# A change to a kernel

A Trainium2 kernel in raw Bass. Each change is traced through the code before it is run; then its result is given, and at the end why.

## The inputs

From the reference program:

~~~python
D_MODEL = 2048
BATCH = 1
SEQ = 512
DEPTH = 1
DEC_BATCH = 8
DEC_SEQ = 4
PAST_LEN = 1024
PAGE_SIZE = 128
N_META = 16
HEAD_DIM = 64
ATTN_WIDTH = D_MODEL // 2
N_HEADS = ATTN_WIDTH // HEAD_DIM
N_KV_HEADS = 2
GROUP = N_HEADS // N_KV_HEADS
KV_WIDTH = N_KV_HEADS * HEAD_DIM
WINDOW = 128
BLOCK = WINDOW
CONV_CH = D_MODEL - ATTN_WIDTH
CONV_WIDTH = 31
MIX_WIDTH = ATTN_WIDTH + CONV_CH
IN_COLS = ATTN_WIDTH + 2 * KV_WIDTH + 2 * CONV_CH
D_FF = 5504
FFN_CONV_WIDTH = 3
LN_EPS = 1e-5
ALPHA = (2 * DEPTH) ** 0.25
BETA = (8 * DEPTH) ** -0.25
kernel_name = 'hymba_conformer_swa_sink_convffn_step'
_drawn_inputs = setup_inputs
def setup_inputs(seed: int = 0) -> dict:
    key = jax.random.key(seed)
    ks = jax.random.split(key, 24)
    def nrm(k, shape, scale):
        return jax.random.normal(k, shape, jnp.float32) * scale
    return {
        'x_prompt': nrm(ks[0], (BATCH, SEQ, D_MODEL), 1.0),
        'x_sample': nrm(ks[1], (DEC_BATCH, DEC_SEQ, D_MODEL), 1.0),
        'state_attn_k': nrm(ks[2], (DEPTH, DEC_BATCH, WINDOW, N_KV_HEADS, HEAD_DIM), 1.0),
        'state_attn_v': nrm(ks[3], (DEPTH, DEC_BATCH, WINDOW, N_KV_HEADS, HEAD_DIM), 1.0),
        'state_conv': nrm(ks[4], (DEPTH, DEC_BATCH, CONV_WIDTH - 1, CONV_CH), 0.5),
        'state_ffn_conv': nrm(ks[5], (DEPTH, DEC_BATCH, FFN_CONV_WIDTH - 1, 2 * D_FF), 1.0),
        'meta_tokens': nrm(ks[6], (N_META, D_MODEL), 1.0),
        'w_in': nrm(ks[7], (DEPTH, D_MODEL, IN_COLS), D_MODEL ** -0.5),
        'b_in': nrm(ks[8], (DEPTH, IN_COLS), 0.02),
        'attn_sinks': nrm(ks[9], (DEPTH, N_HEADS), 1.0),
        'conv_w': nrm(ks[10], (DEPTH, CONV_WIDTH, CONV_CH), CONV_WIDTH ** -0.5),
        'conv_b': nrm(ks[11], (DEPTH, CONV_CH), 0.02),
        'conv_ln_g': 1.0 + nrm(ks[12], (DEPTH, CONV_CH), 0.02),
        'conv_ln_b': nrm(ks[13], (DEPTH, CONV_CH), 0.02),
        'w_out': nrm(ks[14], (DEPTH, MIX_WIDTH, D_MODEL), MIX_WIDTH ** -0.5 * BETA),
        'b_out': nrm(ks[15], (DEPTH, D_MODEL), 0.02),
        'ln1_g': 1.0 + nrm(ks[16], (DEPTH, D_MODEL), 0.02),
        'ln1_b': nrm(ks[17], (DEPTH, D_MODEL), 0.02),
        'ffn_w_up': nrm(ks[18], (DEPTH, D_MODEL, 2 * D_FF), D_MODEL ** -0.5),
        'ffn_conv_w': nrm(ks[19], (DEPTH, FFN_CONV_WIDTH, 2 * D_FF), FFN_CONV_WIDTH ** -0.5),
        'ffn_conv_b': nrm(ks[20], (DEPTH, 2 * D_FF), 0.02),
        'ffn_w_down': nrm(ks[21], (DEPTH, D_FF, D_MODEL), D_FF ** -0.5 * BETA),
        'ln2_g': 1.0 + nrm(ks[22], (DEPTH, D_MODEL), 0.02),
        'ln2_b': nrm(ks[23], (DEPTH, D_MODEL), 0.02),
    }
def setup_inputs(seed=0):
    import zlib
    import numpy as np
    out = dict(_drawn_inputs(seed))
    spreads = {}
    factors = {'b_in': 2.712,
     'attn_sinks': 8.0,
     'conv_b': 6.563,
     'conv_ln_g': 8.0,
     'conv_ln_b': 8.0,
     'b_out': 3.197,
     'ln1_g': 2.787,
     'ln1_b': 2.713,
     'ffn_conv_b': 6.999,
     'ln2_g': 2.828,
     'ln2_b': 2.878}
    for name, (base, spread) in spreads.items():
        noise = np.random.default_rng([zlib.crc32(name.encode()), seed]).standard_normal(out[name].shape)
        drawn = base * np.exp(spread * noise) if base else spread * noise
        out[name] = __import__('jax').numpy.asarray(drawn.astype(out[name].dtype))
    for name, factor in factors.items():
        out[name] = (out[name] * factor).astype(out[name].dtype)
    return out
~~~

## The kernel

This version passes the check below. Parts that the changes do not touch are left out, as marked.

~~~python
from contextlib import ExitStack, contextmanager
import numpy as np
import concourse.bass as bass
from concourse import mybir
F32 = mybir.dt.float32
F32R = mybir.dt.float32r
BF16 = mybir.dt.bfloat16
ALU = mybir.AluOpType
ACT = mybir.ActivationFunctionType
AX = mybir.AxisListType
P = 128
D_MODEL = 2048
SEQ, N_META = 512, 16
# ... lines 14 to 16 left out
TOK = N_PROMPT + N_SAMPLE
HALF = TOK // 2
REST = N_PROMPT - HALF
FTAPS = 3
D0 = N_META
U0 = D0 - (FTAPS - 1)
W0 = U0 - U0 % 4
# ... lines 24 to 27 left out
W_TOK, D_TOK = TOK - W0, TOK - D0
# ... lines 29 to 38 left out
FT = D_FF // P
# ... lines 40 to 43 left out
X_PART = 2
# ... lines 45 to 51 left out
OUT_A = OUT0 + KT
UP0 = OUT_A + 2 * KT
N_PROD = 7
N_UP = N_PROD * FT
SLOTS = 3
HT = W_TOK // 2
# ... lines 58 to 69 left out
HD = (D0 + TOK) // 2 - D0
BANK_OF = (4, 5, 6, 5, 4, 5, 6)
# ... lines 72 to 78 stand in the diff
ALL_COMB = KT + 5 * GROUPS
T_AT = {2: 1, 3: 2, 1: 3, 5: 4}
# ... lines 81 to 95 left out
H_COLS = H_PROMPT + DEC_B * H_SEQ
H_OUT = H_COLS - (FTAPS - 1)
H_FIRST = W0 + HT - U0
H_MID = N_PROMPT - (W0 + HT)
KEYS_S = WINDOW + N_SAMPLE
XS = 4 * KEYS_S
# ... lines 102 to 104 left out
QUARTER = D_TOK // 4
Q_MEAN, Q_SQUARE, RSTD_BANK = 4, 6, 2
C_QUARTER = W_TOK // 4
# ... lines 108 to 125 left out
def build(nc, dram):
    ctx = ExitStack()
    with ctx:
        base = (nc.sbuf_base + 63) // 64 * 64
        big = KT * TOK * 4
        def at(name, shape, dtype, offset):
            assert offset % 32 == 0 and offset + int(np.prod(shape[1:])) * 4 // (2 if dtype == BF16 else 1) \
                <= nc.sbuf_usable_end - base, name
            return nc.alloc_sbuf_tensor_at(name, shape, dtype, offset=base + offset)
# ... lines 135 to 143 left out
        r1, r2 = 0, 2 * big
# ... lines 145 to 156 left out
        early = Region(r2 + big // 2, r2 + big)
# ... lines 158 to 184 left out
        left = Region(keep.at, nc.sbuf_usable_end - base)
# ... lines 186 to 196 left out
        w_hi3 = at("w_hi3", [P, 1024], F32R, r2 + big)
        w_lo3 = at("w_lo3", [P, 1024], F32R, r2 + big + 4096)
        xn = at("xn", [P, 2, TOK], F32, left.at)
        down_start = left.at
# ... lines 201 to 212 stand in the diff
        d_s3 = [down_at("d_s3", [P, PAIRS * P]), None]
        first_raw = [at(f"first_raw{i}", [P, F_TILES * P], F32, down_at.at + i * F_TILES * P * 4) for i in range(3)]
# ... lines 215 to 221 left out
        ln = Region(4 * big, comb_end)
        ln_shift1 = ln("ln_shift1", [P, TOK])
# ... lines 224 to 229 stand in the diff
        sq2 = at("sq2", [P, 2, TOK], F32, spare_slots(1))
        ln_rstd2 = at("ln_rstd2", [P, TOK], F32, spare_slots(2, 1))
        ln_mu2 = at("ln_mu2", [P, TOK], F32, spare_slots(2, 2))
        ln_sum2 = at("ln_sum2", [P, TOK], F32, spare_slots(3))
        f_hi = at("f_hi", [P, 8, 2 * HT], F32R, big + POS[0] * 64 * HT)[:, PAIRS:, :]
        f_lo = at("f_lo", [P, 8, 2 * HT], F32R, big + POS[1] * 64 * HT)[:, PAIRS:, :]
        f_raw = at("f_raw", [P, 8, 2 * HT], F32, big + POS[1] * 64 * HT)[:, PAIRS:, :]
# ... lines 237 to 240 left out
        ff = Region(r1, big)
        raw_a22 = ff("raw_a22", [P, 1024])
        u_two = ff("u_two", [P, HT])
        u_three = ff("u_three", [P, HT])
        assert ff.at <= 4 * TOK * 4
        raw_a12 = ff("raw_a12", [P, 1024])
        hbuf = ff("hbuf", [P, 2, H_COLS])
# ... lines 248 to 252 left out
        acc = ctx.enter_context(nc.psum_tensor("acc", [P, 4, 2, 512], F32))
# ... lines 254 to 269 left out
        def bank(b, c0=0, c1=HT):
            return acc[:, b // 2, b % 2, c0:c1]
        def whi(n):
            return w_hi[:, n % SLOTS, :] if n % SLOTS < 2 else w_hi2[:, :]
        def wlo(n):
            return w_lo[:, n % SLOTS, :] if n % SLOTS < 2 else w_lo2[:, :]
# ... lines 276 to 299 left out
        first_half, second_half = slice(W0, W0 + HT), slice(W0 + HT, TOK)
# ... lines 301 to 303 left out
        def out_hi(i):
            return w_hi[:, i % 3, :] if i % 3 < 2 else w_hi3[:, :]
        def out_lo(i):
            return w_lo[:, i % 3, :] if i % 3 < 2 else w_lo3[:, :]
# ... lines 308 to 314 stand in the diff
        def group_rows(g, t, h):
# ... lines 316 to 320 left out
        def twice(b):
            return bank(b).unsqueeze(1).broadcast_to([P, 2, HT])
        def prod_comb(j, k, b):
            return comb[:, POS[j], k, b, :]
        def sem(name):
            return ctx.enter_context(nc.semaphore(name))
        x_loaded = [sem(f"x_loaded{i}") for i in range(KT // X_PART)]
# ... lines 328 to 333 left out
        hi_ready, lo_ready, half_used = sem("hi_ready"), sem("lo_ready"), sem("half_used")
# ... lines 335 to 346 left out
        a11_in, s1_in, s3_in, a12_in, a22_in = sem("a11_in"), sem("s1_in"), sem("s3_in"), sem("a12_in"), sem("a22_in")
        s1_summed, s3_summed, s2_made, s4_made, s2_loaded, s2_first, s4_first = sem("s1_summed"), sem("s3_summed"), sem("s2_made"), sem("s4_made"), sem("s2_loaded"), sem("s2_first"), sem("s4_first")
        up_hi, up_lo, up_used = sem("up_hi"), sem("up_lo"), sem("up_used")
        x1_ready, x1_early, x1_spilled, comb_hi, comb_ready, t_made = sem("x1_ready"), sem("x1_early"), sem("x1_spilled"), sem("comb_hi"), sem("comb_ready"), sem("t_made")
        p1_copied, u2_made, u3_made = sem("p1_copied"), sem("u2_made"), sem("u3_made")
        c11_made, c12_made, c21_made, c22_made = sem("c11_made"), sem("c12_made"), sem("c21_made"), sem("c22_made")
# ... lines 353 to 371 left out
        def _(sp):
# ... lines 373 to 406 left out
            def quarter(f, q):
                return dram["w_up"][bass.ds(f * 4 + q, 1)].rearrange("a p c -> (a p) c")
            def load_a11(f):
                sp.dma_start(raw_a11[:, :], quarter(f, 0)).then_inc(a11_in, 16)
            def load_s1(f):
                sp.dma_start(sum_1[:, :], quarter(f, 2)).then_inc(s1_in, 16)
            def load_s3(f):
                sp.dma_start(sum_3[:, :], quarter(f, 0)).then_inc(s3_in, 16)
            def load_a12(f):
                sp.dma_start(raw_a12[:, :], quarter(f, 1)).then_inc(a12_in, 16)
            def load_a22(f):
                sp.dma_start(raw_a22[:, :], quarter(f, 3)).then_inc(a22_in, 16)
# ... lines 419 to 421 left out
            def up_loads(f, p):
                sp.wait_ge(s2_made, f)
                sp.wait_ge(up_lo, nth(f, 0))
                load_a11(f + 1)
                sp.wait_ge(up_lo, nth(f, 2))
                load_s1(f + 1)
                sp.wait_ge(up_lo, nth(f, 3))
                load_s3(f + 1)
                sp.wait_ge(up_lo, nth(f, 4))
                sp.wait_ge(s4_made, f)
                load_a12(f + 1)
                spill(f - 1, p)
                sp.wait_ge(up_lo, nth(f, 5))
                load_a22(f + 1)
            for i in range(N_PASS):
                if i == 2:
                    sp.wait_ge(ln_out, CT)
                if i == KT + 4:
                    sp.wait_ge(attn_out, KT)
# ... lines 441 to 452 stand in the diff
            sp.wait_ge(t_made, 8)
# ... lines 454 to 456 left out
            sp.wait_ge(up_lo, nth(0, 2))
# ... lines 458 to 460 left out
            sp.wait_ge(up_lo, nth(0, 3))
            load_s3(1)
            sp.wait_ge(x1_spilled, 64)
            sp.wait_ge(t_made, 16)
# ... lines 465 to 474 stand in the diff
            def load_pair(p):
# ... lines 476 to 486 left out
            def load_d_a11(b):
                sp.dma_start(d_a11[:, :], quarter_down(b, 0)).then_inc(a11_in, 16)
# ... lines 489 to 498 left out
            sp.wait_ge(up_lo, last + 3)
            load_d_a11(0)
            load_d_s1(0)
            sp.wait_ge(up_lo, last + 4)
# ... lines 503 to 567 left out
        def _(pe):
            def half(n, slot, a, rhs_hi, rhs_lo, cut, k0=0, nk=8, first=True, last=True, ready=None):
                pe.wait_ge(lo_ready, n + 1)
                for k in range(nk):
# ... lines 572 to 575 left out
                    for q, (wt, x) in enumerate(terms):
                        for h, (c0, c1) in enumerate(cut):
                            mm = pe.matmul(acc[:, a, h, 0:c1 - c0], wt[:, slot, w], x[:, t, c0:c1],
                                           start=first and k == 0 and q == 0, stop=last and k == nk - 1 and q == 2)
                mm.then_inc(half_used, 1)
            def row_tile(n, slot, a, k, t, rhs_hi, rhs_lo, cut, start, stop):
                w = slice(k * P, (k + 1) * P)
                for q, (wt, x) in enumerate([(w_hi, rhs_hi), (w_hi, rhs_lo), (w_lo, rhs_hi)]):
                    for h, (c0, c1) in enumerate(cut):
                        mm = pe.matmul(acc[:, a, h, 0:c1 - c0], wt[:, slot, w], x[:, t, c0:c1],
                                       start=start and q == 0, stop=stop and q == 2)
                return mm
            def pair(n, accs, rhs_hi, rhs_lo, cut, k0, order, ready, nk=8, first=True, last=True):
                done = [0, 0]
                for slot in order:
# ... lines 591 to 595 left out
                    mm = row_tile(n, slot, accs[slot], k, k0 + k, rhs_hi, rhs_lo, cut, first and k == 0, last and k == nk - 1)
# ... lines 597 to 606 left out
            def stat(a, which, src, cut):
                for h, (c0, c1) in enumerate(cut):
                    mm = pe.matmul(acc[:, a, h, 0:c1 - c0], ones[:, which, :], src[:, c0:c1], start=True, stop=True)
# ... lines 610 to 620 left out
            def scores(j, first):
# ... lines 622 to 626 left out
                for pair in range(2):
                    for r in (2 * pair, 2 * pair + 1):
                        for kv in range(N_KV):
                            o, c = slice(kv * HEAD, (kv + 1) * HEAD), (r % 2) * 256
                            mm = pe.matmul(S(2 * kv + pair)[:, c:c + 256], q_s[o, N_META + P * r:N_META + P * (r + 1)],
                                           kT[o, P * r:P * r + 256], start=True, stop=True)
                    mm.then_inc(scores_ready, 1)
            def turn(j):
                for i, b in enumerate(BANKS):
                    pe.wait_ge(probs_ready, j * 4 + i + 1)
                    for c in range(4):
                        mm = pe.transpose(S(b)[:, c * P:(c + 1) * P], probs[:, b, c * P:(c + 1) * P], ident[:, :])
                    mm.then_inc(turned, 1)
            def weigh(j):
                for n, b in enumerate(BANKS):
                    pe.wait_ge(turned_out, j * 4 + n + 1)
                    o = slice(b // 2 * HEAD, (b // 2 + 1) * HEAD)
                    for i in range(2):
                        r = b % 2 * 2 + i
                        for t in range(2):
                            mm = pe.matmul(S(0)[o, r * P:(r + 1) * P], v_tok[:, r + t, o],
# ... lines 648 to 672 left out
            def small_parts(k):
# ... lines 674 to 678 left out
                for kv in range(N_KV):
# ... lines 680 to 689 left out
                    mm = pe.matmul(acc[:, 0, kv, 2 * KEYS_S:2 * KEYS_S + N_META], q_meta[o, :, :].rearrange("p j t -> p (j t)"),
# ... lines 691 to 709 left out
            for kv in range(N_KV):
                mm = pe.transpose(acc[0:N_META, 1, 0, kv * P:(kv + 1) * P], xs[:, XS + kv * N_META:XS + (kv + 1) * N_META], ident[:, :])
# ... lines 712 to 715 left out
            for kv in range(N_KV):
# ... lines 717 to 725 left out
                mm = pe.matmul(out[o, 2 * P:3 * P], v_small[0:N_META, 1, o], small_meta[0:N_META, kv, :], start=True, stop=True)
# ... lines 727 to 729 left out
            def out_conv(i):
# ... lines 731 to 736 left out
                for k in range(8):
# ... lines 738 to 742 left out
                    for q, (wt, x) in enumerate(((out_hi(i), conv_hi), (out_hi(i), conv_lo), (out_lo(i), conv_hi))):
                        mm = pe.matmul(bank(4 + m % 4), wt[:, w], x[:, k, half_cols[h]], start=k == 0 and q == 0, stop=k == 7 and q == 2)
# ... lines 745 to 758 left out
            def quarters(b, src, which, first, count):
                for g in range(4):
                    t0 = first + g * count
                    mm = pe.matmul(acc[32 * g:32 * g + 32, b // 2, b % 2, 0:count], ones[:, which, 0:32], src[:, t0:t0 + count],
# ... lines 763 to 774 left out
            quarters(C_MEAN, ln_sum, 0, W0, C_QUARTER).then_inc(stat_mm, 1)
            pe.wait_ge(conv_sq_added, CT)
            quarters(C_SQUARE, conv_sq, 0, W0, C_QUARTER).then_inc(stat_mm, 1)
# ... lines 778 to 782 left out
            for g in range(4):
                mm = pe.matmul(acc[:, 3, g // 2, (g % 2) * C_QUARTER:(g % 2 + 1) * C_QUARTER],
                               ident[:, 32 * g:32 * g + 1].broadcast_to([P, P]), c_rstd, start=True, stop=True)
            mm.then_inc(stat_mm, 1)
# ... lines 787 to 792 left out
            for i in range(N_OUT):
# ... lines 794 to 800 left out
            def stat_term(a, src, cut, start, stop):
# ... lines 802 to 837 stand in the diff
                up_product(f, 5, n + 5, made[3])
                pe.wait_ge(c22_made, f + 1)
# ... lines 840 to 855 stand in the diff
                    pe.wait_ge(f_out, d - 3)
                elif d == 0:
                    pe.wait_ge(c11_made, FT)
# ... lines 859 to 861 left out
            def first_tile(d):
                n = N_UP + d
                pe.wait_ge(up_lo, n + 1)
                pe.wait_ge(f_lo_made, F_TILES)
                first_free(d)
                for t in range(F_TILES):
                    for q, (wt, x) in enumerate(((whi(n), f_hi), (whi(n), f_lo), (wlo(n), f_hi))):
                        for h in range(2):
                            mm = pe.matmul(acc[:, (d + 2) % 4, h, 0:HD], wt[:, t * P:(t + 1) * P], x[:, t, h * HD:(h + 1) * HD],
                                           start=t == 0 and q == 0, stop=t == F_TILES - 1 and q == 2)
                mm.then_inc(up_used, 1)
# ... lines 873 to 888 left out
            def down_product(b, s):
# ... lines 890 to 895 left out
                for e in range(PAIRS):
                    p = PAIRS * c + e
                    for q, (wt, lo) in enumerate(((whi(n), 0), (whi(n), 1), (wlo(n), 0))):
                        mm = pe.matmul(bank(a, 0, HD), wt[:, e * P:(e + 1) * P], item(j, p, lo),
# ... lines 900 to 917 left out
            for g in range(4):
                mm = pe.matmul(bank(RSTD_BANK + g, 0, QUARTER), ones[32 * g:32 * g + 1, 2, :], q_rstd[32 * g:32 * g + 1, :],
# ... lines 920 to 922 left out
        def _(act):
# ... lines 924 to 1084 left out
            def row_mean(h):
                act.wait_ge(row_stat, 2 * h + 1)
                act.activation(ln_mu[:, half_cols[h]], bank(2 * h), ACT.Copy).then_inc(row_mu, 1)
# ... lines 1088 to 1093 left out
            def comb_top(j, k, src):
                act.activation(prod_comb(j, k, 0), src, ACT.Copy).then_inc(comb_hi, 1)
# ... lines 1096 to 1103 left out
            for m in range(KT):
# ... lines 1105 to 1112 left out
                if m == 4:
                    conv_dev()
# ... lines 1115 to 1122 stand in the diff
                    row_square(i - 2)
                if i == KT + 2:
# ... lines 1125 to 1127 left out
            for i in range(2):
                row_square(N_OUT - 2 + i)
                if N_OUT + i - KT - 6 in ROWS_AT:
                    first_rows(ROWS_AT.index(N_OUT + i - KT - 6))
# ... lines 1132 to 1134 left out
                    act.wait_ge(sq_summed, max(1, q - 2))
                act.activation(sq2[:, q % 2, D0:], resid[:, last_row(q), D0:], ACT.Square).then_inc(squared, 1)
# ... lines 1137 to 1143 stand in the diff
            def hi_s2(f, n):
                if isinstance(f, int) and f == 0:
# ... lines 1146 to 1155 left out
            def hi_a12(f, n):
                act.wait_ge(a12_in, f * 16)
                up_hi_of(n, raw_a12)
# ... lines 1159 to 1169 left out
            act.wait_ge(half_used, UP0)
            act.wait_ge(up_used, 1)
            act.activation(p_one[:, :], bank(4), ACT.Copy).then_inc(p1_copied, 1)
            hi_s2(0, 1)
            def second_rows(g):
                act.wait_ge(row_scaled, KT + 2 * g + 2)
# ... lines 1176 to 1181 stand in the diff
                act.wait_ge(t_made, 4 * g + T_AT[j])
# ... lines 1183 to 1208 stand in the diff
                if not (isinstance(f, int) and f == 0):
                    act.wait_ge(prod_done, f)
                act.activation(tbuf[:, a, :], hbuf[:, a, 0:H_OUT], ACT.Identity, scale=pcol("ffn_w", f * 6 + 3 * a),
# ... lines 1212 to 1216 left out
            def tap0_gate(f):
                act.wait_ge(c11_made, f + 1)
# ... lines 1219 to 1222 left out
                act.activation(tbuf[:, 0, :], tbuf[:, 0, :], ACT.Silu).then_inc(silu_done, 1)
            def up_first(f, n):
# ... lines 1225 to 1258 stand in the diff
                act.activation(whi(n)[:, 0:src.shape[-1]], src, ACT.Copy).then_inc(up_hi, 1)
            def first_top(d):
                act.wait_ge(up_used, N_UP + d - 2)
                act.wait_ge(out_in[d % 3], (len(range(d % 3, N_PASS, 3)) + d // 3 + 1) * 16)
                weight_top(N_UP + d, first_raw[d % 3][:, :])
            def down_top(b, s):
                n = DOWN0 + N_PROD * b + s
                act.wait_ge(up_used, n - 2)
                if s == 0:
                    act.wait_ge(a11_in, 16 * (FT + b))
# ... lines 1269 to 1314 left out
            def early_top(p, k):
                if k in (5, 6, 7):
                    raw_top((0, 4, 6)[k - 5], p)
                elif 1 <= k <= 4:
                    sum_item_top((2, 3, 1, 5)[k - 1], p)
# ... lines 1320 to 1407 left out
        def _(dve):
# ... lines 1409 to 1592 left out
            def cut_lo(which, k, split):
                dve.wait_ge(cut_hi, LN_BASE[which] + k + 1)
                dst, hi = split
# ... lines 1596 to 1604 left out
            def residual(ct):
# ... lines 1606 to 1609 left out
                if ct < N_PLAIN:
                    dve.wait_ge(half_used, OUT0 + ct + 1)
# ... lines 1612 to 1622 left out
                dve.wait_ge(half_used, OUT0 + ct + 1)
                dve.scalar_tensor_tensor(out=halves(r), in0=AW(a), scalar=pcol("b_out", ct), in1=halves(x), op0=ALU.add,
                                         op1=ALU.add).then_inc(attn_out, 1)
            def row_shift(ct):
                r = resid[:, ct, W0:]
                dve.wait_ge(attn_out, ct + 1)
                if ct:
                    dve.scalar_tensor_tensor(out=r, in0=r, scalar=pcol("b_out", ct), in1=ln_shift1[:, W0:], op0=ALU.add,
                                             op1=ALU.subtract).then_inc(row_shifted, 1)
                else:
                    dve.tensor_tensor(r, r, ln_shift1[:, W0:], ALU.subtract).then_inc(row_shifted, 1)
            def prep_out(i):
# ... lines 1635 to 1642 stand in the diff
                if m < N_PLAIN:
                    dve.wait_ge(row_shifted, m + 1)
                else:
                    dve.wait_ge(attn_out, m + 1)
                dve.tensor_tensor(r, r, bank(4 + m % 4), ALU.add).then_inc(row_added, 1)
            def row_variance(h):
# ... lines 1649 to 1651 left out
                st.did(dve.tensor_tensor(ln_sum[:, t], bank(2 * h), ln_mu[:, t], ALU.mult))
                st.wait()
                st.did(dve.tensor_tensor(ln_rstd1[:, t], bank(2 * h + 1), ln_sum[:, t], ALU.subtract))
                st.wait()
                dve.tensor_scalar(ln_rstd1[:, t], ln_rstd1[:, t], 0.0, LN_EPS, ALU.max, ALU.add).then_inc(row_var, 1)
            def row_inverse(h):
                t = half_cols[h]
                dve.wait_ge(row_std, h + 1)
                dve.reciprocal(bank(2 * h + 1), ln_rstd1[:, t]).then_inc(row_rstd, 1)
            def first_scale(k):
                dve.wait_ge(row_rstd, 2)
                rows = [resid[:, k + 8 * t, first_half] for t in range(2)]
                for r in rows:
                    dve.tensor_tensor(r, r, bank(0), ALU.subtract).then_inc(row_off, 1)
                for t, r in enumerate(rows):
                    dve.wait_ge(row_off, 2 * k + t + 1)
                    dve.tensor_tensor(r, r, bank(1), ALU.mult).then_inc(row_scaled, 1)
            def comb_low(j, k, src, count):
                dve.wait_ge(comb_hi, count)
                dve.tensor_tensor(prod_comb(j, k, 1), src, prod_comb(j, k, 0).bitcast(F32), ALU.subtract).then_inc(comb_ready, 1)
# ... lines 1672 to 1691 left out
                    cut_lo(0, m - LN_AT - 1, (conv_lo, conv_hi))
            for i in range(N_OUT):
# ... lines 1694 to 1699 stand in the diff
                    row_inverse(0)
                if i - KT - 5 in ROWS_AT:
                    first_scale(ROWS_AT.index(i - KT - 5))
                if i - KT - 7 in ROWS_AT:
                    first_low(ROWS_AT.index(i - KT - 7))
            row_add(N_OUT - 1)
            for k in range(8):
                if ROWS_AT[k] + KT + 7 >= N_OUT:
                    first_low(k)
            def up_lo_of(n, src):
                dve.tensor_tensor(wlo(n), src[:, :], whi(n).bitcast(F32), ALU.subtract).then_inc(up_lo, 1)
            def low(f, j, n, src):
                dve.wait_ge(up_hi, nth(f, j))
                up_lo_of(n + j, src)
# ... lines 1714 to 1720 stand in the diff
                dve.wait_ge(up_lo, nth(f, 1))
                dve.tensor_tensor(sum_2[:, :], sum_2[:, :], raw_a12[:, :], ALU.add).then_inc(s4_made, 1)
            dve.wait_ge(row_added, 2 * KT)
            row_variance(1)
            def centre(g):
                for t in range(2):
                    r = group_rows(g, t, 1)
                    dve.tensor_tensor(r, r, twice(2), ALU.subtract).then_inc(row_off, 1)
            def stretch(g):
                dve.wait_ge(row_rstd, 3)
                for t in range(2):
                    r = group_rows(g, t, 1)
                    dve.wait_ge(row_off, KT + 2 * g + t + 1)
                    dve.tensor_tensor(r, r, twice(3), ALU.mult).then_inc(row_scaled, 1)
# ... lines 1735 to 1740 stand in the diff
                dve.wait_ge(t_made, 4 * g + T_AT[2])
                dve.scalar_tensor_tensor(out=t_of[1], in0=t_of[2], scalar=-1.0, in1=b22, op0=ALU.mult, op1=ALU.subtract).then_inc(t_made, 1)
                dve.wait_ge(t_made, 4 * g + T_AT[1])
                dve.scalar_tensor_tensor(out=t_of[5], in0=t_of[1], scalar=-1.0, in1=b21, op0=ALU.mult, op1=ALU.subtract).then_inc(t_made, 1)
            def lows_of(j, g):
                dve.wait_ge(t_made, 4 * g + 4)
                src = group_rows(g, 1, 1) if j == 6 else group_sum(j, g)
                dve.wait_ge(comb_hi, KT + (1, 2, 3, 5, 6).index(j) * GROUPS + g + 1)
                dve.tensor_tensor(group_comb(j, g, 1), src, group_comb(j, g, 0).bitcast(F32), ALU.subtract).then_inc(comb_ready, 1)
# ... lines 1750 to 1764 left out
            low(0, 2, 0, sum_1)
# ... lines 1766 to 1768 left out
            def seqs(ap):
                return ap.rearrange("p (s t) -> p s t", s=DEC_B)
# ... lines 1771 to 1777 stand in the diff
                    dve.wait_ge(taps_done[0], f)
                prompt, sample = second(0)
                dve.tensor_tensor(prompt, bank(6, 0, H_MID), u_two[:, 0:H_MID], ALU.add)
                dve.tensor_tensor(sample, seqs(bank(6, H_MID)), seqs(u_two[:, H_MID:]), ALU.add).then_inc(c12_made, 1)
            def c22(f):
                dve.wait_ge(u3_made, f + 1)
                if not (isinstance(f, int) and f == 0):
                    dve.wait_ge(saved[1], f)
                    dve.wait_ge(taps_done[1], f)
                prompt, sample = second(1)
                dve.scalar_tensor_tensor(out=prompt, in0=bank(6, 0, H_MID), scalar=-1.0, in1=u_three[:, 0:H_MID], op0=ALU.mult, op1=ALU.subtract)
# ... lines 1789 to 1804 stand in the diff
                    if k == 2:
                        dve.wait_ge(tap1_done[a], f + 1)
                    dve.scalar_tensor_tensor(out=tbuf[:, a, :], in0=hbuf[:, a, k:k + H_OUT], scalar=pcol("ffn_w", f * 6 + (3 * a + k)),
                                             in1=tbuf[:, a, :], op0=ALU.mult, op1=ALU.add).then_inc(tap1_done[a] if k == 1 else taps_done[a], 1)
            def gated(f, p):
                dve.wait_ge(silu_done, f + 1)
                dve.wait_ge(taps_done[1], f + 1)
                if not (isinstance(f, int) and f < 3):
                    dve.wait_ge(act_spilled, f * 16 - 32)
                dve.tensor_tensor(prod_f[:, p, 0:SEQ], tbuf[:, 0, 0:SEQ], tbuf[:, 1, 0:SEQ], ALU.mult)
                v = [bass.AP(tensor=tbuf, offset=a * H_OUT + H_PROMPT, ap=[[2 * H_OUT, P], [H_SEQ, DEC_B], [1, DEC_T]]) for a in range(2)]
                dve.tensor_tensor(seqs(prod_f[:, p, SEQ:D_TOK]), v[0], v[1], ALU.mult).then_inc(prod_done, 1)
            def up_block(f, n, p, last=False):
                c12(f - 1)
                low(f, 2, n, sum_1)
                taps(f - 1, 1)
# ... lines 1821 to 1827 stand in the diff
                u3(f)
                c22(f)
                low(f, 6, n, sum_2)
                if not last:
                    low(f + 1, 0, n + 7, raw_a11)
                    make_s2(f + 1)
                    c21(f)
                    low(f + 1, 1, n + 7, sum_2)
            for g in range(GROUPS):
                lows_of(2, g)
            low(0, 3, 0, sum_3)
# ... lines 1839 to 1842 left out
            low(0, 5, 0, raw_a22)
# ... lines 1844 to 1846 left out
            dve.wait_ge(x1_spilled, 64)
            c22(0)
# ... lines 1849 to 1855 stand in the diff
            up_block(1, N_PROD, 0)
            up_block(2, 2 * N_PROD, 1)
            up_block(3, 3 * N_PROD, 2)
            with dve.Fori(0, (FT - 7) // 3) as i:
                for b in range(3):
                    up_block(i * 3 + (4 + b), N_PROD * (4 + b), b)
            for f in range(FT - 3, FT - 1):
                up_block(f, N_PROD * f, (f - 1) % 3)
            def weight_low(n, src):
                dve.wait_ge(up_hi, n + 1)
                cols = src.shape[-1]
                dve.tensor_tensor(wlo(n)[:, 0:cols], src, whi(n)[:, 0:cols].bitcast(F32), ALU.subtract).then_inc(up_lo, 1)
            def first_act_low(a):
                dve.wait_ge(f_hi_made, a + 1)
                dve.tensor_tensor(f_lo[:, a, 0:D_TOK], f_raw[:, a, 0:D_TOK], f_hi[:, a, 0:D_TOK].bitcast(F32), ALU.subtract).then_inc(f_lo_made, 1)
# ... lines 1871 to 1879 left out
            def make_d_s2(b):
                dve.wait_ge(s1_sums[b % 2], nth_sum(b))
                dve.wait_ge(a11_in, 16 * (FT + b))
# ... lines 1883 to 2173 left out
            def quarter(f, q):
                return dram["w_up"][bass.ds(f * 4 + q, 1)].rearrange("a p c -> (a p) c")
# ... lines 2176 to 2194 left out
            def up_block(f):
                save(f - 1, 0, c12_made)
                history(f, 1)
                sum_s1(f + 1)
                history(f, 0)
                sum_s3(f + 1)
                save(f, 1, c22_made)
# ... lines 2202 to 2357 left out
~~~

## The check

Each version is built for the chip and then run in the instruction-level simulator with its race detector on. The run must end, and the outputs must be finite and agree with the reference within bounds. A version can fail by a data race, a semaphore race, a deadlock, NaN or inf, wrong values, a read of memory that it has not written, or a refusal by the build. The simulator fills memory that was never written with NaN and refuses most reads of bytes that still belong to an earlier tile. The race detector takes semaphore waits and drains, with what follows from them, as order. Queue order serves between TensorE's matmuls and transposes, except in the row-tile case below; on another engine it does not order a compute instruction's write after an earlier compute instruction's read, whatever the distance. It also counts as data races, when nothing orders them, two engines on one PSUM bank and 32-partition quadrant, reads included; two matmuls from different row tiles of one tiling mode into one bank and quadrant; and two Pool instructions in which different Q7 cores both read or both write the same 16 partitions, the cores being counted from each operand's start partition. A wait on an engine's compute instruction covers its earlier compute instructions. Most reads of SBUF or PSUM bytes last written under another tensor's name are refused, padding included.

## Change 1, to the kernel above

~~~diff
--- before.py
+++ after.py
@@ -72,7 +72,9 @@
 POS = (0, 2, 3, 4, 1, 5, 6)
 N_OUT = 2 * KT
 N_PASS = N_OUT + 2
-ORDER0 = (1, 3, 4, 5, 2, 6, 7)
+MADE = ((3, 5, 6, 7, 4, 8, 9), (1, 10, 11, 12, 2, 13, 14))
+USED = ((1, 5, 6, 7, 3, 8, 9), (2, 10, 11, 12, 4, 13, 14))
+EARLY_AT = (10, 13)
 SUMMED = KT - 4
 ROWS_AT = (0, 1, 3, 4, 5, 7, 8, 10)
 GROUPS = 4
@@ -201,12 +203,14 @@
         raw_a11 = left("raw_a11", [P, 1024])
         sum_1 = left("sum_1", [P, 1024])
         sum_3 = left("sum_3", [P, 1024])
+        spare_at = left.at
         left("spare", [P, SPARE, TOK])
         ln_mu = at("ln_mu", [P, TOK], F32, left.at - 2 * TOK * 4)
         ln_rs = at("ln_rs", [P, TOK], F32, left.at - 3 * TOK * 4)
         tb = at("tb", [P, 2, TOK], F32, left.at - TOK * 4)
         sum_2 = left("sum_2", [P, 1024])
         p_one = left("p_one", [P, HT])
+        p_one1 = at("p_one1", [P, HT], F32, spare_at + 2 * TOK * 4)
         down_at = Region(down_start, left.at)
         d_a11 = down_at("d_a11", [P, PAIRS * P])
         d_s1 = [down_at("d_s1", [P, PAIRS * P]), None]
@@ -224,6 +228,9 @@
         ln.at = 4 * big + 3328
         ln_sq1 = ln("ln_sq1", [P, 2, TOK])
         ln_rstd1 = ln("ln_rstd1", [P, TOK])
+        early_hi = [at("early_hi0", [P, 1024], F32R, r2 + 4 * TOK * 4), at("early_hi1", [P, 1024], F32R, r2 + big + 8192)]
+        early_lo = [ln("early_lo0", [P, 1024], F32R), at("early_lo1", [P, 1024], F32R, r2 + big + 12288)]
+        early_a12 = at("early_a12", [P, 1024], F32, r2 + big + 12288)
         def spare_slots(r, n=0):
             return big + (r * 8 + 4) * 8 * HT + n * D_TOK * 4 - D0 * 4
         ln_sq2 = at("ln_sq2", [P, 2, TOK], F32, spare_slots(0))
@@ -308,7 +315,15 @@
         def out_raw(i):
             return stage[:, i % 3, :] if i % 3 < 2 else sum_3[:, :]
         def nth(f, j):
-            return f * N_PROD + j + 1 if not (isinstance(f, int) and f == 0) else ORDER0[j]
+            return f * N_PROD + j + 1 if not (isinstance(f, int) and f < 2) else MADE[f][j]
+        def nth_used(f, j):
+            return f * N_PROD + j + 1 if not (isinstance(f, int) and f < 2) else USED[f][j]
+        def block_one(f):
+            return isinstance(f, int) and f == 1
+        def first_product(f):
+            return p_one1[:, :] if block_one(f) else p_one[:, :]
+        def c11_bank(f):
+            return 7 if block_one(f) else 4
         def row_and_square(m, h):
             square = 2 * KT + m % 4
             return resid[:, m:square + 1:square - m, half_cols[h]]
@@ -441,12 +456,15 @@
                     sp.dma_start(sum_2[:, :], dram["w_up"][2]).then_inc(s2_loaded, 16)
                     load_s1(0)
                 load_out(i)
-            sp.wait_ge(up_lo, 1)
+                if i == 3:
+                    sp.wait_ge(half_used, OUT_A)
+                    load_a11(1)
+                    sp.dma_start(early_a12[:, :], quarter(1, 1)).then_inc(x_loaded[0], 16)
+            sp.wait_ge(up_lo, nth(0, 0))
             load_s3(0)
             def spill_rows(k, done):
                 sp.wait_ge(x1_ready, KT + 4 * (k // 2) + 4)
                 sp.dma_start(dram["x1_spill"][:, k::8, :], resid[:, k:KT:8, D0:]).then_inc(done, 16)
-            load_a11(1)
             for k in range(4):
                 spill_rows(k, x1_early)
             sp.wait_ge(x1_early, 64)
@@ -465,10 +483,11 @@
             load_a12(1)
             sp.wait_ge(up_lo, nth(0, 5))
             load_a22(1)
+            up_loads(1, 0)
             with sp.Fori(0, (FT - 4) // 3) as i:
                 for b in range(3):
-                    up_loads(i * 3 + (1 + b), b)
-            for f in range(FT - 3, FT - 1):
+                    up_loads(i * 3 + (2 + b), (1 + b) % 3)
+            for f in range(FT - 2, FT - 1):
                 up_loads(f, (f - 1) % 3)
             def load_first(d):
                 sp.dma_start(first_raw[d % 3][:, :], dram["w_first"][M_FIRST[d]]).then_inc(out_in[d % 3], 16)
@@ -802,36 +821,37 @@
                 for h, (c0, c1) in enumerate(cut):
                     mm = pe.matmul(acc[:, a, h, 0:c1 - c0], ones[:, 1, :], src[:, c0:c1], start=start, stop=stop)
                 return mm
-            def up_row(hi, lo, j, k, start, stop):
-                for q, (wt, b) in enumerate(((hi, 0), (hi, 1), (lo, 0))):
-                    mm = pe.matmul(bank(BANK_OF[j]), wt[:, k * P:(k + 1) * P], prod_comb(j, k, b), start=start and q == 0,
+            def up_row(hi, lo, b, j, k, start, stop):
+                for q, (wt, c) in enumerate(((hi, 0), (hi, 1), (lo, 0))):
+                    mm = pe.matmul(bank(b), wt[:, k * P:(k + 1) * P], prod_comb(j, k, c), start=start and q == 0,
                                    stop=stop and q == 2, skip_group_check=True)
                 return mm
-            def early_product(i, j):
-                pe.wait_ge(up_lo, ORDER0[j])
+            def early_product(f, j, hi, lo):
+                pe.wait_ge(up_lo, nth(f, j))
                 for k in range(8):
-                    mm = up_row(out_hi(i), out_lo(i), j, k, j == 0 and k == 0, k == 7)
+                    mm = up_row(hi, lo, c11_bank(f), j, k, j == 0 and k == 0, k == 7)
                 mm.then_inc(up_used, 1)
             def up_product(f, j, n, made=None):
                 pe.wait_ge(up_lo, nth(f, j))
                 for k in range(8):
                     if made is not None and k % 2 == 0:
                         pe.wait_ge(comb_ready, made + k // 2 + 1)
-                    mm = up_row(whi(n), wlo(n), j, k, j < 3 and k == 0, k == 7)
+                    mm = up_row(whi(n), wlo(n), BANK_OF[j], j, k, j < 3 and k == 0, k == 7)
                 mm.then_inc(up_used, 1)
             def up_block(f, n):
-                pe.wait_ge(c11_made, f)
-                up_product(f, 0, n)
+                if not block_one(f):
+                    pe.wait_ge(c11_made, f)
+                    up_product(f, 0, n)
                 pe.wait_ge(c21_made, f)
                 up_product(f, 1, n + 1)
                 pe.wait_ge(c12_made, f)
                 up_product(f, 2, n + 2)
-                up_rest(f, n)
-            def up_rest(f, n, first=False):
+                up_rest(f, n, early=block_one(f))
+            def up_rest(f, n, first=False, early=False):
                 made = [KT + p * GROUPS if first else None for p in range(5)]
                 pe.wait_ge(u2_made, f + 1)
                 up_product(f, 3, n + 3, made[2])
-                if not first:
+                if not early:
                     pe.wait_ge(p1_copied, f + 1)
                     up_product(f, 4, n + 4)
                 pe.wait_ge(u3_made, f + 1)
@@ -840,16 +860,20 @@
                 up_product(f, 6, n + 6, made[4])
             pe.wait_ge(row_added, 2 * KT)
             pe.wait_ge(comb_ready, KT)
-            early_product(N_OUT, 0)
+            early_product(0, 0, out_hi(N_OUT), out_lo(N_OUT))
+            early_product(1, 0, early_hi[0], early_lo[0])
             pe.wait_ge(p1_copied, 1)
-            early_product(N_OUT + 1, 4)
+            early_product(0, 4, out_hi(N_OUT + 1), out_lo(N_OUT + 1))
+            pe.wait_ge(p1_copied, 2)
+            early_product(1, 4, early_hi[1], early_lo[1])
             for j in (1, 2):
                 up_product(0, j, j, KT + (j - 1) * GROUPS)
-            up_rest(0, 0, first=True)
+            up_rest(0, 0, first=True, early=True)
+            up_block(1, N_PROD)
             with pe.Fori(0, (FT - 4) // 3) as i:
                 for b in range(3):
-                    up_block(i * 3 + (1 + b), N_PROD * (1 + b))
-            for f in range(FT - 3, FT):
+                    up_block(i * 3 + (2 + b), N_PROD * (2 + b))
+            for f in range(FT - 2, FT):
                 up_block(f, N_PROD * f)
             def first_free(d):
                 if d >= 4:
@@ -1115,8 +1139,16 @@
                     shift_out(1, 0, halves(ln_shift1[:, toks(1)]))
                 if LN_AT <= m < LN_AT + CT:
                     ln_tile(0, m - LN_AT, ACT.Silu, "cln_g", "cln_b", conv_hi)
+            def early_weight_top(k):
+                if k:
+                    act.wait_ge(x_loaded[0], 32)
+                else:
+                    act.wait_ge(a11_in, 16)
+                act.activation(early_hi[k][:, :], (raw_a11, early_a12)[k][:, :], ACT.Copy).then_inc(up_hi, 1)
             for i in range(N_OUT):
                 prep_out(i + 2)
+                if i in EARLY_AT:
+                    early_weight_top(EARLY_AT.index(i))
                 if i - KT - 6 in ROWS_AT:
                     first_rows(ROWS_AT.index(i - KT - 6))
                 if i >= 2:
@@ -1137,7 +1169,7 @@
             def up_hi_of(n, src):
                 act.activation(whi(n), src[:, :], ACT.Copy).then_inc(up_hi, 1)
             def slot_free(f, j):
-                act.wait_ge(up_used, f * N_PROD + (j - 2))
+                act.wait_ge(up_used, f * N_PROD + (j - 2) if not (isinstance(f, int) and f < 2) else nth_used(1, j - 3) if j > 2 else nth_used(0, 6))
             def hi_a11(f, n):
                 act.wait_ge(a11_in, f * 16)
                 up_hi_of(n, raw_a11)
@@ -1176,6 +1208,9 @@
                 for t in range(2):
                     for k in (2 * g, 2 * g + 1):
                         x1_tile(1, k + 8 * t)
+                if g == 1:
+                    act.wait_ge(up_used, nth_used(1, 0))
+                    act.activation(first_product(1), bank(c11_bank(1)), ACT.Copy).then_inc(p1_copied, 1)
             def group_top(j, g, src):
                 act.activation(group_comb(j, g, 0), src, ACT.Copy).then_inc(comb_hi, 1)
             def sum_top(j, g):
@@ -1183,26 +1218,26 @@
                 group_top(j, g, group_sum(j, g))
             second_rows(0)
             second_rows(1)
-            act.wait_ge(up_lo, 2)
+            act.wait_ge(up_lo, nth(0, 4))
             hi_s1(0, 2)
             sum_top(1, 0)
             second_rows(2)
             sum_top(1, 1)
             second_rows(3)
             sum_top(1, 2)
-            act.wait_ge(up_used, 2)
+            act.wait_ge(up_used, nth_used(0, 4))
             hi_s3(0, 3)
             sum_top(1, 3)
             for j in (2, 3, 5):
                 for g in range(GROUPS):
                     sum_top(j, g)
                 if j == 3:
-                    act.wait_ge(up_used, ORDER0[2])
+                    act.wait_ge(up_used, nth_used(0, 2))
                     hi_a22(0, 5)
             for g in range(GROUPS):
                 act.wait_ge(x1_ready, KT + 4 * g + 4)
                 group_top(6, g, group_rows(g, 1, 1))
-            act.wait_ge(up_used, ORDER0[3])
+            act.wait_ge(up_used, nth_used(0, 3))
             hi_s4(0, 6)
             def tap0(f, a):
                 act.wait_ge(hist_in[a], f + 1)
@@ -1225,34 +1260,41 @@
                 slot_free(f, 2)
                 hi_s1(f, n + 2)
                 tap0_up(f - 1)
-                act.wait_ge(up_used, f * N_PROD + 1)
-                act.activation(p_one[:, :], bank(4), ACT.Copy).then_inc(p1_copied, 1)
+                if not block_one(f):
+                    act.wait_ge(up_used, f * N_PROD + 1)
+                    act.activation(p_one[:, :], bank(4), ACT.Copy).then_inc(p1_copied, 1)
                 hi_s3(f, n + 3)
                 tap0_gate(f - 1)
-                slot_free(f, 4)
-                hi_a12(f, n + 4)
+                if not block_one(f):
+                    slot_free(f, 4)
+                    hi_a12(f, n + 4)
                 silu(f - 1)
                 slot_free(f, 5)
                 hi_a22(f, n + 5)
                 slot_free(f, 6)
                 hi_s4(f, n + 6)
-                act.wait_ge(up_used, f * N_PROD + 5)
+                act.wait_ge(up_used, nth_used(f, 4))
                 act.wait_ge(taps_done[0], f)
-                act.activation(hbuf[:, 0, 0:H_FIRST], bank(4, U0 - W0), ACT.Copy).then_inc(c11_made, 1)
+                act.activation(hbuf[:, 0, 0:H_FIRST], bank(c11_bank(f), U0 - W0), ACT.Copy).then_inc(c11_made, 1)
             def up_next(f, n):
-                hi_a11(f + 1, n + 7)
-                slot_free(f, 8)
+                if not (isinstance(f, int) and f == 0):
+                    hi_a11(f + 1, n + 7)
+                    slot_free(f, 8)
+                else:
+                    act.wait_ge(up_used, nth_used(0, 5))
                 hi_s2(f + 1, n + 8)
             act.wait_ge(x1_early, 64)
             act.wait_ge(x1_spilled, 64)
             act.wait_ge(comb_ready, ALL_COMB)
             act.activation(hbuf[:, 0, 0:H_FIRST], bank(4, U0 - W0), ACT.Copy).then_inc(c11_made, 1)
             up_next(0, 0)
+            up_first(1, N_PROD)
+            up_next(1, N_PROD)
             with act.Fori(0, (FT - 4) // 3) as i:
                 for b in range(3):
-                    up_first(i * 3 + (1 + b), N_PROD * (1 + b))
-                    up_next(i * 3 + (1 + b), N_PROD * (1 + b))
-            for f in range(FT - 3, FT - 1):
+                    up_first(i * 3 + (2 + b), N_PROD * (2 + b))
+                    up_next(i * 3 + (2 + b), N_PROD * (2 + b))
+            for f in range(FT - 2, FT - 1):
                 up_first(f, N_PROD * f)
                 up_next(f, N_PROD * f)
             def weight_top(n, src):
@@ -1635,8 +1677,12 @@
                 if i < N_OUT:
                     dve.wait_ge(hi_ready, OUT_A + i + 1)
                 else:
-                    dve.wait_ge(up_hi, i - N_OUT + 1)
+                    dve.wait_ge(up_hi, i - N_OUT + 3)
                 dve.tensor_tensor(out_lo(i), out_raw(i), out_hi(i).bitcast(F32), ALU.subtract).then_inc(lo_ready if i < N_OUT else up_lo, 1)
+            def early_low(k):
+                dve.wait_ge(up_hi, k + 1)
+                dve.tensor_tensor(early_lo[k][:, :], (raw_a11, early_a12)[k][:, :], early_hi[k][:, :].bitcast(F32),
+                                  ALU.subtract).then_inc(up_lo, 1)
             def row_add(i):
                 m, r = i % KT, resid[:, i % KT, half_cols[i // KT]]
                 dve.wait_ge(half_used, OUT_A + i + 1)
@@ -1694,6 +1740,8 @@
                 if i >= 1:
                     row_add(i - 1)
                 prep_out(i + 2)
+                if i - 1 in EARLY_AT:
+                    early_low(EARLY_AT.index(i - 1))
                 if i == KT + 3:
                     row_variance(0)
                 if i == KT + 4:
@@ -1714,7 +1762,7 @@
             def make_s2(f):
                 dve.wait_ge(s1_summed, f * 16 + 16)
                 dve.wait_ge(a11_in, f * 16)
-                dve.wait_ge(up_lo, f * N_PROD)
+                dve.wait_ge(up_lo, nth(f - 1, 6))
                 dve.tensor_tensor(sum_2[:, :], sum_1[:, :], raw_a11[:, :], ALU.add).then_inc(s2_made, 1)
             def make_s4(f):
                 dve.wait_ge(a12_in, f * 16)
@@ -1735,6 +1783,8 @@
             def sums_of(g):
                 b11, b12, b21, b22 = group_rows(g, 0, 0), group_rows(g, 0, 1), group_rows(g, 1, 0), group_rows(g, 1, 1)
                 t_of = {j: group_sum(j, g) for j in (1, 2, 3, 5)}
+                if g == 2:
+                    dve.wait_ge(up_used, nth_used(1, 4))
                 dve.wait_ge(x1_ready, KT + 4 * g + 4)
                 dve.tensor_tensor(t_of[2], b11, b12, ALU.subtract).then_inc(t_made, 1)
                 dve.tensor_tensor(t_of[3], b22, b12, ALU.subtract).then_inc(t_made, 1)
@@ -1771,7 +1821,7 @@
             def second(a):
                 return hbuf[:, a, H_FIRST:H_PROMPT], seqs(hbuf[:, a, H_PROMPT:H_COLS])[:, :, 2:H_SEQ]
             def c12(f):
-                dve.wait_ge(up_used, f * N_PROD + 7)
+                dve.wait_ge(up_used, nth_used(f, 6))
                 dve.wait_ge(u2_made, f + 1)
                 if not (isinstance(f, int) and f == 0):
                     dve.wait_ge(saved[0], f)
@@ -1789,16 +1839,16 @@
                 dve.scalar_tensor_tensor(out=sample, in0=seqs(bank(6, H_MID)), scalar=-1.0, in1=seqs(u_three[:, H_MID:]), op0=ALU.mult,
                                          op1=ALU.subtract).then_inc(c22_made, 1)
             def c21(f):
-                dve.wait_ge(up_used, f * N_PROD + 6)
-                dve.scalar_tensor_tensor(out=hbuf[:, 1, 0:H_FIRST], in0=bank(5, U0 - W0), scalar=-1.0, in1=p_one[:, U0 - W0:], op0=ALU.mult,
+                dve.wait_ge(up_used, nth_used(f, 5))
+                dve.scalar_tensor_tensor(out=hbuf[:, 1, 0:H_FIRST], in0=bank(5, U0 - W0), scalar=-1.0, in1=first_product(f)[:, U0 - W0:], op0=ALU.mult,
                                          op1=ALU.subtract).then_inc(c21_made, 1)
             def u2(f):
-                dve.wait_ge(up_used, nth(f, 1))
+                dve.wait_ge(up_used, nth_used(f, 1))
                 dve.wait_ge(p1_copied, f + 1)
-                dve.tensor_tensor(u_two[:, :], bank(5), p_one[:, :], ALU.add).then_inc(u2_made, 1)
+                dve.tensor_tensor(u_two[:, :], bank(5), first_product(f), ALU.add).then_inc(u2_made, 1)
             def u3(f):
-                dve.wait_ge(up_used, nth(f, 3))
-                dve.tensor_tensor(u_three[:, :], bank(5), p_one[:, :], ALU.add).then_inc(u3_made, 1)
+                dve.wait_ge(up_used, nth_used(f, 3))
+                dve.tensor_tensor(u_three[:, :], bank(5), first_product(f), ALU.add).then_inc(u3_made, 1)
             def taps(f, a):
                 dve.wait_ge(tap0_done[a], f + 1)
                 for k in (1, 2):
@@ -1821,7 +1871,8 @@
                 low(f, 3, n, sum_3)
                 taps(f - 1, 0)
                 u2(f)
-                low(f, 4, n, raw_a12)
+                if not block_one(f):
+                    low(f, 4, n, raw_a12)
                 make_s4(f)
                 low(f, 5, n, raw_a22)
                 gated(f - 1, p)
@@ -1849,7 +1900,6 @@
             low(0, 6, 0, sum_2)
             for g in range(GROUPS):
                 lows_of(6, g)
-            low(1, 0, N_PROD, raw_a11)
             make_s2(1)
             c21(0)
             low(1, 1, N_PROD, sum_2)
~~~

### Trace

1. Hunks in order.
 - `MADE`, `USED` and `EARLY_AT` replace `ORDER0`.
 - New buffers are `p_one1`, `early_hi`, `early_lo` and `early_a12`.
 - `nth`/`nth_used` split `up_lo`/`up_hi` numbers from `up_used` numbers. `c11_bank(1)` is 7.
 - SP loads `raw_a11` and `early_a12` at `i == 3` (`a11_in`, `x_loaded[0]`) and peels `up_loads(1, 0)`.
 - PE runs products 0 and 4 of block 1 early and peels block 1.
 - ACT adds `early_weight_top`, a new `slot_free`, a copy to `p_one1` in `second_rows(1)`, and a peel.
 - DVE adds `early_low`, a `sums_of(2)` gate, renumbered waits, and drops `low(1, 0)` and `low(1, 4)`.

2. Does the make order match `MADE`? The ACT increments of `up_hi` run as follows: `early_weight_top` at i=10 and i=13 gives 1 and 2. The two passes at N_OUT give 3 and 4, and DVE waits `i - N_OUT + 3`. Then s2, s1, s3, a22, s4 of block 0 give 5 to 9, s2 of block 1 gives 10, and s1, s3, a22, s4 give 11 to 14. `hi_a11(2)` gives 15 = 2·7+0+1. DVE makes `up_lo` in the same order: `early_low` at i=11 and i=14, `prep_out` at i=30 and i=31, then the lows. Every entry agrees.

3. Does PE match `USED`? Its order is (0,0)=1, (1,0)=2, (0,4)=3, (1,4)=4, then 0's j=1,2,3,5,6 = 5..9, then 1's j=1,2,3,5,6 = 10..14. Block 2 starts at 15. These are the tuple values.

4. Are weight slots overwritten too early? Block 0: n=3 takes slot 0 after `nth_used(0, 4)`=3, n=5 takes slot 2 after 6, and n=6 takes slot 0 after 7. Block 1 takes these:
 - n=8, slot 2, last used by n=5: the wait is `nth_used(0, 5)`=8.
 - n=9, slot 0, after n=6: 9.
 - n=10, slot 1: n=7 and n=4 never went there, so n=1 (5) matters, covered by 9.
 - n=12 after n=9: `slot_free(1, 5)` gives `nth_used(1, 2)`=11.
 - n=13 after n=10: 12.
 - n=14, slot 2, after n=8 (10): covered by 12.
 - n=15 after n=12: `slot_free(1, 8)` gives 13.
 - n=16 after n=13: `slot_free(2, 2)` gives 14.
 All hold, and the low halves follow through `up_hi`.

5. Loops, with FT=43: 13 trips. Trips of three cover f=2..4, a middle trip f=20..22, and the last f=38..40. The peeled tail is f=41 on SP and ACT, and 41, 42 on PE. The SP spill slot is `(1 + b) % 3`: f=2 gives 1 and f=41 gives 40%3=1, matching DVE's `(f - 1) % 3`. Slots repeat because 21 is a multiple of 3.

6. PSUM. Bank 7 was last a row bank; PE waits `row_added, 2 * KT` first. Product 0 of block 1 starts it, and `p1_copied` 2 holds product 4 until the ACT copy ends. Product 4 starts nothing (`j == 0 and k == 0`), so it accumulates; the Trainium skill, page PSUM, says `has_written` bits persist until the next starting matmul on that bank and quadrant. BANK_OF names only 4, 5 and 6, so none starts in bank 7 until the read in `up_first(1)`. Bank 4 is restarted only by block 2, after `c11_made` 2. No conflict appears.

7. Where do the early buffers lie? big = 16·560·4 = 35840, r2 = 71680, HT = 274, and each comb product is 64·274 = 17536 bytes with rows of 2192, taking comb from big as `f_hi` implies.
 - `early_hi0` is 80640..84736, right after the four square tiles (resid rows 32 to 35, ending at 80640). In comb it is j=1, k=4..6.
 - `early_hi1` is 115712..119808, j=3, k=4..6.
 - `early_lo1` and `early_a12` are 119808..123904, j=3 k=6..7 plus 384 bytes of j=5, k=0, high half.
 - `early_lo0` is 4·big+3328+4480+2240 = 153408 to 157504, below 158592, j=6, k=5..7.
 Offsets are multiples of 32.

8. Can comb writes hit them before PE is done? Groups 2 and 3 of j=1 and j=3 follow `sums_of(2)`, which waits `nth_used(1, 4)`=4; the ACT tops follow `t_made`. Groups 0 and 1 end at k=3, below all of these. The 384 bytes of j=5 group 0 belong to the high half. `lows_of` still reads `group_sum` after the high half is written, so the sum is not in that half. The high write `sum_top(5, 0)` comes after ACT's `nth_used(0, 2)`=6. The j=6 tops come later still.

9. `early_low(1)` reads `early_a12` and writes `early_lo1` on the same bytes. It is one instruction, same positions, fp32, without a two-port mode for `tensor_tensor`. Each name is written before it is read, and ACT's read of `early_a12` is ordered by `up_hi` 2.

10. Does anything deadlock? PE waits `p1_copied` 2, which needs `up_used` 2 and `row_scaled` KT+4. DVE blocks at `sums_of(2)` on `up_used` 4, yet that call itself needs `x1_ready` KT+12, so stretch(1) precedes it. PE's products 0 need only `row_added, 2 * KT`, `up_lo` 3 and 1 and comb KT. SP's wait on `half_used, OUT_A` comes after `load_out(3)`, and PE's passes before OUT_A are not seen to need later loads. No cycle closes.

11. `p_one1`: u2(1) waits `p1_copied` 2, and u3 and c21 follow it on DVE. PE reaches `up_used` 15 only after blocks 0 and 1, so `p_one` is free when block 2 writes it. The bytes are tile 2 of `spare`, perhaps ln_mu, ln_rs or tb; `row_scaled` KT+4 covers the DVE users. SPARE and `x1_tile` are left out.

12. Moved loads. `raw_a11` lies on `xn`, whose users are left out. Could `residual(15)` read `xn` as its `halves(x)` operand? It also starts on `half_used` OUT_A, so it would be unordered with this DMA. The old wait `attn_out, KT` before `load_s1(0)` makes that thinkable, but no printed line names `xn` there. Likewise `x_loaded[0]` at 32 assumes one earlier load of 16. Reload of `raw_a11` for block 2 waits `s2_made` 1, after every reader. `raw_a12` still feeds `make_s4(1)` and is reloaded after `s4_made` 1.

13. Values: block 1's product 0 uses quarter(1, 0) and product 4 quarter(1, 1), the same quarters as before, on the same comb items j=0 and j=4, ready at `comb_ready` KT. `make_s2(1)` waits `nth(0, 6)`=9 and `make_s2(2)` waits 14, both the last low reading `sum_2`.

14. Weighing: numbering, slots, banks and overlaid comb bytes all close. The riskiest new access is the early DMA into `raw_a11`, then the early buffers in comb, closed by `dve.wait_ge(up_used, nth_used(1, 4))`. What stays open is a possible data race on `xn` or on earlier tenants of those bytes, which no printed line shows. The forecast is a pass.

Verdict before the run: it passes the check (chance of passing: 66 in 100).

### Result

The version passed the check.

## Why change 1 passed

A near version deadlocked:

~~~text
DeadlockException: Deadlock detected!
simulate(): machine quiescent with 46 timeline(s) still parked — deadlock:
  core 0 I-11820: parked on SemWait { wait: SyncWait { sync_type: semaphore, id: 191, ant_name: Some("up_used"), wait_mode: sem_ge_imm, wait_value: Some(14), wait_reg: None }, receive_overhead_ns: 4 }
  core 0 I-15540: parked on SemWait { wait: SyncWait { sync_type: semaphore, id: 189, ant_name: Some("up_hi"), wait_mode: sem_ge_imm, wait_value: Some(11), wait_reg: None }, receive_overhead_ns: 7 }
[cut]
~~~

From that version to this one:

~~~diff
--- before.py
+++ after.py
@@ -1140,5 +1140,5 @@
                 if LN_AT <= m < LN_AT + CT:
                     ln_tile(0, m - LN_AT, ACT.Silu, "cln_g", "cln_b", conv_hi)
-            def early_top(k):
+            def early_weight_top(k):
                 if k:
                     act.wait_ge(x_loaded[0], 32)
@@ -1149,5 +1149,5 @@
                 prep_out(i + 2)
                 if i in EARLY_AT:
-                    early_top(EARLY_AT.index(i))
+                    early_weight_top(EARLY_AT.index(i))
                 if i - KT - 6 in ROWS_AT:
                     first_rows(ROWS_AT.index(i - KT - 6))
@@ -1170,5 +1170,5 @@
                 act.activation(whi(n), src[:, :], ACT.Copy).then_inc(up_hi, 1)
             def slot_free(f, j):
-                act.wait_ge(up_used, f * N_PROD + (j - 2) if not (isinstance(f, int) and f < 2) else nth_used(f, j - 3))
+                act.wait_ge(up_used, f * N_PROD + (j - 2) if not (isinstance(f, int) and f < 2) else nth_used(1, j - 3) if j > 2 else nth_used(0, 6))
             def hi_a11(f, n):
                 act.wait_ge(a11_in, f * 16)
~~~

The most fragile place is where ACT may overwrite a weight slot, now that `up_used` follows `USED` instead of block order. In `up_first(1, N_PROD)`, `slot_free(1, 2)` stands before `hi_s1(f, n + 2)`, which writes n=9, slot 0. Its last reader is n=6, product 6 of block 0, so `nth_used(0, 6)`=9 is the needed wait.

The near version computed `nth_used(f, j - 3)` with f=1, j=2. Index -1 wraps in Python to `USED[1][6]`=14, the last product of block 1. The message shows that value: I-11820 is parked on `up_used` 14, likely this wait. I-15540 waits for `up_hi` 11, likely DVE's `low(1, 2)` with `nth(1, 2)`=11, which only the `hi_s1` behind the ACT wait can supply. PE cannot run product 2 of block 1 without `up_lo` 11, so `up_used` stops at 10 at most. The cycle follows from the code.

The new branch `if j > 2` leaves the other calls at the right counts: j=5, 6 and 8 give 11, 12 and 13. Each covers the last read of the slot taken. The overlaid early buffers are protected by `dve.wait_ge(up_used, nth_used(1, 4))` for comb groups 2 and 3, and by ACT's `nth_used(0, 2)` before the j=5 tops.

The trace in hindsight. The forecast was right. Step 4 decided it: it follows each slot to its last reader and gets 9 for n=9, the very wait that was 14 in the near version. Step 12 rested on left-out lines: the tenants of `xn` and the earlier increments of `x_loaded[0]`. Step 11 left SPARE and `x1_tile` open, step 8 inferred where `group_sum` lies, and step 10 placed stretch(1) by an inference about unprinted DVE order. The pass under the race detector settles these doubts for this checker. Nothing was run on a chip.

To carry over. When a slot-reuse wait is changed from arithmetic to a table lookup, evaluate the index for every call, the smallest j first: an index of -1 silently picks the last entry and can make an instruction wait for work that depends on it.
